# A change to a kernel

A Trainium2 kernel in raw Bass. Each change is traced through the code before it is run; then its result is given, and at the end why.

## The inputs

From the reference program:

~~~python
D_MODEL = 1024
BATCH = 1
SEQ = 512
DEPTH = 1
NORM_EPS = 1e-6
D_FF = 2816
MACARON_WEIGHT = 0.5
DN_HEADS = 4
DN_HEAD_DIM = 128
DN_WIDTH = DN_HEADS * DN_HEAD_DIM
DN_CONV = 4
DN_CHUNK = 64
MB_HEADS = 8
MB_HEAD_DIM = 64
MB_WIDTH = MB_HEADS * MB_HEAD_DIM
MB_BLOCK = 256
MB_TOPK = 3
MB_QBLOCK = 64
ALIBI_MAX_BIAS = 8.0
PROJ_WIDTH = 4 * DN_WIDTH + 2 * DN_HEADS + 3 * MB_WIDTH + 2 * D_MODEL
kernel_name = "hybrid_deltanet_moba_macaron"
_drawn_inputs = setup_inputs
def setup_inputs(seed: int = 0) -> dict:
    key = jax.random.key(seed)
    ks = jax.random.split(key, 24)
    f32 = jnp.float32
    def dense(k, fan_in, fan_out):
        return jax.random.normal(k, (DEPTH, fan_in, fan_out), f32) * fan_in ** -0.5
    def gain(k, n):
        return 1.0 + 0.02 * jax.random.normal(k, (DEPTH, n), f32)
    x = jax.random.normal(ks[0], (BATCH, SEQ, D_MODEL), f32)
    dt = jnp.exp(jax.random.uniform(ks[9], (DEPTH, DN_HEADS), f32, math.log(1e-3), math.log(1e-1)))
    dn_dt_bias = dt + jnp.log(-jnp.expm1(-dt))
    dn_a_log = jnp.log(jax.random.uniform(ks[10], (DEPTH, DN_HEADS), f32, 1.0, 16.0))
    return {
        'x': x,
        'ffn1_pre_w': gain(ks[1], D_MODEL),
        'ffn1_w_gate': dense(ks[2], D_MODEL, D_FF),
        'ffn1_w_up': dense(ks[3], D_MODEL, D_FF),
        'ffn1_w_down': dense(ks[4], D_FF, D_MODEL),
        'ffn1_post_w': gain(ks[5], D_MODEL),
        'mix_pre_w': gain(ks[6], D_MODEL),
        'w_in': dense(ks[7], D_MODEL, PROJ_WIDTH),
        'dn_conv_w': jax.random.normal(ks[8], (DEPTH, DN_CONV, 3 * DN_WIDTH), f32) * DN_CONV ** -0.5,
        'dn_a_log': dn_a_log,
        'dn_dt_bias': dn_dt_bias,
        'dn_norm_w': gain(ks[11], DN_HEAD_DIM),
        'w_branch_dn': dense(ks[12], DN_WIDTH, D_MODEL),
        'w_branch_mb': dense(ks[13], MB_WIDTH, D_MODEL),
        'w_out': dense(ks[14], D_MODEL, D_MODEL),
        'mix_post_w': gain(ks[15], D_MODEL),
        'ffn2_pre_w': gain(ks[16], D_MODEL),
        'ffn2_w_gate': dense(ks[17], D_MODEL, D_FF),
        'ffn2_w_up': dense(ks[18], D_MODEL, D_FF),
        'ffn2_w_down': dense(ks[19], D_FF, D_MODEL),
        'ffn2_post_w': gain(ks[20], D_MODEL),
    }
def setup_inputs(seed=0):
    import zlib
    import numpy as np
    out = dict(_drawn_inputs(seed))
    spreads = {}
    factors = {'ffn1_pre_w': 2.938,
     'ffn1_post_w': 4.31,
     'dn_norm_w': 4.343,
     'mix_post_w': 11.205,
     'ffn2_pre_w': 19.487,
     'ffn2_post_w': 36.607}
    for name, (base, spread) in spreads.items():
        noise = np.random.default_rng([zlib.crc32(name.encode()), seed]).standard_normal(out[name].shape)
        drawn = base * np.exp(spread * noise) if base else spread * noise
        out[name] = jnp.asarray(drawn.astype(out[name].dtype))
    for name, factor in factors.items():
        out[name] = (out[name] * factor).astype(out[name].dtype)
    return out
~~~

## The kernel

This version passes the check below. Parts that the changes do not touch are left out, as marked.

~~~python
from contextlib import ExitStack
import concourse.bass as bass
from concourse import mybir
F32 = mybir.dt.float32
F32R = mybir.dt.float32r
ALU = mybir.AluOpType
ACT = mybir.ActivationFunctionType
AX = mybir.AxisListType
P = 128
T, D, FF = 512, 1024, 2816
NT, NK, NF = T // P, D // P, FF // P
H, HD = 4, 128
C = 64
MH, MD = 8, 64
EPS = 1e-6
DNW, MBW = H * HD, MH * MD
COL_Z = 3 * DNW
COL_BA = COL_Z + DNW
COL_MBQ = COL_BA + 2 * H
COL_MBV = COL_MBQ + 2 * MBW
COL_GDN = COL_MBV + MBW
COL_GMB = COL_GDN + D
RING = 4
AHEAD = 2
N_FFN = 3 * NF
S_QKV = N_FFN
S_SIDE = S_QKV + 12
S_GATE = S_SIDE + 16
S_BRANCH = S_GATE + 16
S_OUT = S_BRANCH + NK
S_FFN2 = S_OUT + NK
N_SLABS = S_FFN2 + N_FFN
SIDE = ([("qk", j, COL_MBQ + j * P) for j in range(4)] + [("z", j, COL_Z + j * P) for j in range(4)]
        + [("qk", j, COL_MBQ + j * P) for j in range(4, 8)] + [("v", j, COL_MBV + j * P) for j in range(4)])
N_UNITS = MH * NT
STEPS = [[] for _ in range(64)]
for _m in range(N_UNITS + 3):
    STEPS[6 + _m * (58 - 6) // (N_UNITS + 3)].append(_m)
SQUARES = {9: 0, 11: 1, 13: 2, 16: 3}
DN_CLOSE = {19 + t: t for t in range(4)}
MB_CLOSE = {29: (0, 1), 30: (2,), 31: (3,)}
BRANCH_BANKS = (6, 0)
ROW_BANKS = (5, 2, 4, 3)
LEVELS = 6
FINS = (0, NF, NF + NK)
KB = 1024
TURNED = [(i, hf) for hf in range(2) for i in range(2)] + [(i, hf) for i in (2, 3) for hf in range(2)]
SEMAPHORES = """slab_hi slab_lo slab_used const_in const_made ffn_silu ffn_act
split_hi split_lo y_ready y_square y_root y_inverse y_scaled x_done x_square x_root x_inverse h_done
h_turned hT_hi hT_lo wpost_in wpre_in wpre_first x_kept x_back ba_hi ba_lo ba_summed ba_kept ba_ready convw_ready convw_done
exp_b exp_a beta_sum beta_ready dt_added dt_neg dt_min exp_t ln_t relu_t g_sum g_ready a_exp a_neg sums_ready
gc_ready last_diff decay_tok beta_exp chunk_decay
conv_start conv_tap conv_done qkv_done sq_made sq_summed qk_root qk_inverse qk_scale iv_split sel_made qk_rows qk_done
vT_ready v_done z_done mbqk_done mbvT_done mbv_turned mbv_done
gb_ready diff_made eg_made qdec_done neg_made pos_made decay_row decay_col kk_ready qk_ready amat_done
dec_masked attn_done kT_ready kbe_done kdec_done
level_made turned_0 x0_made xc_made y_mat q_ready q_copied dy_ready dx_ready x_mat x_blocks
wt_ready wt_done u_ready u_done
ws_ready vnew_done kv_ready s_done o_ready o_done o_square o_sum o_root o_inverse o_scaled
oT_ready o_gated oT_hi oT_lo
s_ready s_biased s_max p_done pT_ready pT_copied pv_ready p_inverse mb_done gate_kept
gate_dn gate_mb merge_dn merge_mb merge_done out_done""".split()
def hybrid_layer(nc, x_in, ffn, w_in, conv_w, a_log, dt_bias, dn_norm_w, w_dn, w_mb, w_out, norms, out):
    ctx = ExitStack()
    with ctx:
        sem = {n: ctx.enter_context(nc.semaphore(n)) for n in SEMAPHORES}
        raw_in = [ctx.enter_context(nc.semaphore(f"raw_in{i}")) for i in range(RING)]
        x_in_sem = [ctx.enter_context(nc.semaphore(f"x_in{i}")) for i in range(NT)]
        base = nc.sbuf_base + (-nc.sbuf_base) % 32
        def at(name, kb, shape, dt=F32):
            return nc.alloc_sbuf_tensor_at(name, shape, dt, offset=base + int(kb * KB))
# ... lines 72 to 74 left out
        hT_hi = at("hT_hi", 48, [P, NK, T], F32R)
        hT_lo = at("hT_lo", 64, [P, NK, T], F32R)
# ... lines 77 to 84 left out
        one_col = at("one_col", 103.5, [P, 8, 8])
# ... lines 86 to 90 left out
        warm = at("warm", 104.53125, [P, 1])
        eps4 = at("eps4", 104.5625, [P, 1])
        y_ss = at("y_ss", 104.625, [P, 3, NT])
        y_rt = at("y_rt", 104.6875, [P, 3, NT])
        y_iv = at("y_iv", 104.75, [P, 3, NT])
        x_ss = at("x_ss", 104.8125, [P, 3, NT])
        x_rt = at("x_rt", 104.875, [P, 3, NT])
        x_iv = at("x_iv", 104.9375, [P, 3, NT])
        dtb = at("dtb", 105, [P, H])
        alog = at("alog", 105.03125, [P, H])
        nega = at("nega", 105.0625, [P, H])
        nega2 = at("nega2", 105.09375, [P, H])
        qscale = at("qscale", 105.125, [8, 1])
        sel = at("sel", 105.15625, [8, 8], F32R)
        wba_raw = at("wba_raw", 105.25, [P, NK, 8])
        wba_hi = at("wba_hi", 105.5, [P, NK, 8], F32R)
        wba_lo = at("wba_lo", 105.75, [P, NK, 8], F32R)
        small = at("small", 206, [P, 28, NT * H])
        a_hi = at("a_hi", 182, [P, RING, T], F32R)
        a_lo = at("a_lo", 190, [P, RING, T], F32R)
        x = at("x", 106, [P, NT, D])
        hnat = at("hnat", 122, [P, 2, D])
        junk = at("junk", 130, [P, D])
        fact = at("fact", 134, [P, NF * T])
        silu = at("silu", 178, [P, 2, T])
        scaled = at("scaled", 178, [P, D])
        state = at("state", 80, [P, H * HD])
        vnew = at("vnew", 82, [P, T])
        wq = at("wq", 106, [P, NT, H, 2 * P])
        attnT = at("attnT", 122, [P, NT, T])
        kdec = at("kdec", 130, [P, NT, T])
        qkT = at("qkT", 138, [P, 2 * H, T])
        v = at("v", 154, [P, NT, DNW])
        zT = at("zT", 162, [P, H, T])
        mbqk = at("mbqk", 170, [P, 8, T])
        mbv = at("mbv", 186, [P, NT, MBW])
        cacc = at("cacc", 194, [P, 2, T])
        sq = at("sq", 198, [P, 2, T])
        qk_rt = at("qk_rt", 84, [8, T])
        qk_iv = at("qk_iv", 86, [8, T])
        baT = at("baT", 86, [2 * H, T])
        iv_hi = at("iv_hi", 92, [8, T], F32R)
        iv_lo = at("iv_lo", 94, [8, T], F32R)
        vT = at("vT", 88, [P, 2, T])
        amat = at("amat", 194, [P, 2 * H, P])
        cmat = at("cmat", 198, [P, 2 * H, P])
        x_bd = at("x_bd", 84, [P, 2 * H, P])
        x_c = at("x_c", 88, [P, 2 * H, C])
        y_c = at("y_c", 90, [P, 2 * H, C])
        q_c = at("q_c", 92, [P, 2 * H, C])
        mbvT = at("mbvT", 94, [P, T])
        probT = at("probT", 84, [P, 2, T])
        logit = at("logit", 88, [P, 3, T])
        omb = at("omb", 106, [P, NT, MBW])
# ... lines 145 to 154 left out
        x_keep = nc.dram_tensor("x_keep", (T, D), F32, kind="Internal").ap()
        ps = ctx.enter_context(nc.psum_tensor("ps", [P, 8, T], F32))
        (BETA0, BETA1, BETA, DTA, DTN, DTM, EXPT, LNT, RELU, GSUM, G, GC, LASTD, DECT, EGC, BEG,
         CD0, CD1, OSS, ORT, OIV) = range(21)
        PM, PS, PI = 21, 23, 25
        def row(r, n=1):
            return small[:, r:r + n, :].rearrange("p a b -> p (a b)")
        def row_th(r):
            return small[:, r, :].rearrange("p (t h) -> p t h", h=H)
        def heads(ap):
            return ap.rearrange("p (h d) -> p h d", h=H)
        def per_head(r, t, n=1):
            return small[:, r, t * H:(t + n) * H].unsqueeze(2).to_broadcast([P, n * H, HD])
        def over(ap, n):
            return ap.unsqueeze(1).to_broadcast([P, n, ap.shape[-1]])
        def banks(b, n=2):
            return ps[:, b:b + n, :].rearrange("p b (h d) -> p (b h) d", d=P)
        def ybank(i):
            return 2 * i
        def wait_y(eng, st, i):
            if i < NT - 1:
                eng.wait_ge(sem["y_ready"], st * (NT - 1) + i + 1)
            else:
                eng.wait_ge(sem["slab_used"], (S_QKV, S_FFN2, N_SLABS)[st])
        def slab(first, j, i=0):
            return first + j + 4 * i, (first + j) % RING, (first + j) // RING + i
        block = ctx.enter_context(nc.Block())
        @block.sync
        def _(sp):
            def load(number, slot, src, dst=None):
                if dst is None:
                    dst, src = (a.rearrange("p (h n) -> p h n", h=2) for a in (raw[:, slot, :], src))
                m = dst.shape[1] // 2
                for hf in range(2):
                    sp.dma_start(dst[:, hf * m:(hf + 1) * m, :], src[:, hf * m:(hf + 1) * m, :]).then_inc(raw_in[slot], 16)
            def free(number, first=False):
                if not first:
                    sp.wait_ge(sem["slab_lo"], number - RING + 1)
            def col_tile(w, col):
                return w[:, bass.ds(col, P)].rearrange("(k p) n -> p k n", p=P)
            def k_view(slot, k=NK):
                return raw[:, slot, :].rearrange("p (k n) -> p k n", k=k)
            def ffn_loads(f, s0):
                wg, wu, wd = ffn[f]
                def pair(i, first=False):
                    for j in range(4):
                        if first and 0 < j < 3:
                            load_x(j + 1)
                        s, slot, _ = slab(s0, j, i)
                        free(s, first)
                        load(s, slot, col_tile((wg, wu)[j % 2], (2 * i + j // 2) * P), k_view(slot))
# ... lines 206 to 208 left out
                def down(j, i=0):
                    s, slot, _ = slab(s0 + 2 * NF, j, i)
                    free(s)
                    load(s, slot, wd[bass.ds((j + 4 * i) * P, P), :])
# ... lines 213 to 217 left out
            def load_x(i):
                sp.dma_start(x[:, i, :], x_in[i * P:(i + 1) * P, :]).then_inc(x_in_sem[i], 16)
# ... lines 220 to 246 left out
            sp.wait_ge(sem["out_done"], 16 * NT)
        def split_hi(act, number, slot, use, first=False):
            act.wait_ge(raw_in[slot], 32 * (use + 1))
            if not first:
                act.wait_ge(sem["slab_used"], number - RING + 1)
            act.activation(w_hi[:, slot, :], raw[:, slot, :], ACT.Copy).then_inc(sem["slab_hi"], 1)
        def split_lo(dve, number, slot, use):
            dve.wait_ge(sem["slab_hi"], number + 1)
            dve.tensor_tensor(w_lo[:, slot, :], raw[:, slot, :], w_hi[:, slot, :].bitcast(F32),
                              ALU.subtract).then_inc(sem["slab_lo"], 1)
        @block.gpsimd
        def _(pool):
            def const(ins):
                const.n += 1
                ins.then_inc(sem["const_made"], 1)
                pool.wait_ge(sem["const_made"], const.n)
# ... lines 263 to 298 left out
                                         pattern=[[2 * b, P // (2 * b)], [0, b]], channel_multiplier=-1))
            const(pool.iota(alibi[:], pattern=[[1, T]], base=-(T - P), channel_multiplier=-1,
                            allow_small_or_imprecise_dtypes=True))
            const(pool.affine_select(out=alibi[:], in_=alibi[:], compare_op=ALU.is_ge, fill=-1e30,
                                     base=T - P, pattern=[[-1, T]], channel_multiplier=1))
            assert const.n == N_CONST, const.n
            pool.wait_ge(sem["h_done"], NT)
            pool.dma_start(wpre[:], norms[1][0].partition_broadcast(P)).then_inc(sem["wpre_in"], 16)
            pool.wait_ge(sem["h_done"], 2 * NT)
            pool.dma_start(x_keep.rearrange("(t p) d -> p t d", p=P), x[:]).then_inc(sem["x_kept"], 16)
            for j in range(8):
                pool.wait_ge(sem["qkv_done"], j + 1)
                if j >= 2:
                    pool.wait_ge(sem["sq_summed"], j - 1)
                pool.tensor_tensor(sq[:, j % 2, :], qkT[:, j, :], qkT[:, j, :], ALU.mult).then_inc(sem["sq_made"], 1)
            for pair in range(2):
                for l in range(LEVELS):
                    pool.wait_ge(sem["amat_done"], pair + 1)
                    if l == 1:
                        pool.wait_ge(sem["turned_0"], pair + 1)
                        pool.wait_ge(sem["x0_made"], pair + 1)
                    elif l > 1:
                        pool.wait_ge(sem["q_ready"], 5 * pair + l - 1)
                    pool.tensor_tensor(cmat[:], amat[:], over(level[:, l, :], 2 * H), ALU.mult).then_inc(sem["level_made"], 1)
            pool.wait_ge(sem["pv_ready"], MH)
            pool.dma_start(wpost[:], norms[1][1].partition_broadcast(P)).then_inc(sem["wpost_in"], 16)
            pool.wait_ge(sem["merge_done"], NK)
            pool.dma_start(wpre[:], norms[2][0].partition_broadcast(P)).then_inc(sem["wpre_in"], 16)
            pool.wait_ge(sem["x_kept"], 16)
            pool.wait_ge(sem["slab_used"], S_OUT)
            pool.dma_start(x[:], x_keep.rearrange("(t p) d -> p t d", p=P)).then_inc(sem["x_back"], 16)
# ... lines 330 to 332 left out
        def _(act):
            A = act.activation
            ahead = [0]
            def hi_next(first=False):
                if ahead[0] < N_SLABS:
                    s, slot, use = slab(ahead[0], 0)
                    split_hi(act, s, slot, use, first)
                    ahead[0] += 1
            def post(st, i):
                y = ps[:, ybank(i):ybank(i) + 2, :]
                wait_y(act, st, i)
                if st or i:
                    act.wait_ge(sem["y_square"], st * NT + i)
                act.wait_ge(sem["x_square"], min((st + 1) * NT + i, 3 * NT))
                A(junk[:].rearrange("p (a b) -> p a b", a=2), y, ACT.Square, accum_out=y_ss[:, st, i:i + 1]).then_inc(sem["y_square"], 1)
                act.wait_ge(sem["y_square"], st * NT + i + 1)
                k = 1.0 if st == 1 else 4.0
                A(y_rt[:, st, i:i + 1], y_ss[:, st, i:i + 1], ACT.Sqrt, scale=k / D,
                  bias=(eps1 if st == 1 else eps4)[:]).then_inc(sem["y_root"], 1)
            def pre(st, i):
                if st:
# ... lines 354 to 364 left out
            def turned(st, i, hf):
                act.wait_ge(sem["h_turned"], (st * NT + i) * 2 + hf + 1)
                A(hT_hi[:, 4 * hf:4 * hf + 4, i * P:(i + 1) * P],
                  ps[:, ybank(i) + hf, :].rearrange("p (k n) -> p k n", k=4), ACT.Copy).then_inc(sem["hT_hi"], 1)
            def boundary(post_st, pre_st):
                for i in range(NT):
# ... lines 371 to 385 left out
            def split_act(hi, src, k, used=None):
                if used is not None:
                    act.wait_ge(sem["slab_used"], used)
                A(hi[:, k % RING, :], src, ACT.Copy).then_inc(sem["split_hi"], 1)
            def ffn_stage(f, s0):
                def tile(i, j):
                    if isinstance(i, int) and i == j == 0:
                        ahead[0] = s0 + RING
                    else:
                        for q in range(2):
                            split_hi(act, *slab(s0, AHEAD + 2 * j + q, i))
                    act.wait_ge(sem["slab_used"], s0 + 4 * i + 2 * j + 1)
                    if not (isinstance(i, int) and i == 0 and f == 0):
                        act.wait_ge(sem["ffn_act"], f * NF + 2 * i + j - 1)
                    A(silu[:, j, :], ps[:, 2 * j, :], ACT.Silu).then_inc(sem["ffn_silu"], 1)
                for j in range(2):
                    tile(0, j)
                with act.Fori(1, NF // 2 - 1) as i:
                    for j in range(2):
                        tile(i, j)
                if f == 0:
                    act.wait_ge(sem["const_in"], 16 * N_ROWS)
                    A(wba_hi[:], wba_raw[:], ACT.Copy).then_inc(sem["ba_hi"], 1)
                    A(sel[:], ident[0:8, 0:8], ACT.Copy).then_inc(sem["sel_made"], 1)
                    A(nega[:], alog[:], ACT.Exp).then_inc(sem["a_exp"], 1)
                tile(NF // 2 - 1, 0)
                act.wait_ge(sem["ffn_act"], f * NF + NF - 2)
                split_act(a_hi, fact[:, 0:T], 0)
                tile(NF // 2 - 1, 1)
                act.wait_ge(sem["ffn_act"], (f + 1) * NF)
                s1 = s0 + 2 * NF
                def step(j, i=0):
                    k = j + 4 * i
                    if not isinstance(k, int) or k + AHEAD < NF:
                        split_hi(act, *slab(s1, j + AHEAD, i))
                    act.wait_ge(sem["slab_used"], s1 + k - 2)
                    A(a_hi[:, (j + 1) % RING, :], fact[:, bass.ds((k + 1) * T, T)], ACT.Copy).then_inc(sem["split_hi"], 1)
                step(0)
                with act.Fori(0, (NF - 2) // 4 - 1) as i:
                    for j in range(1, 5):
                        step(j, i)
                for k in range(NF - 5, NF - 1):
                    step(k)
                ahead[0] = s1 + NF
# ... lines 430 to 435 left out
            def finish_qkv(j):
                act.wait_ge(sem["conv_done"], j + 1)
                if j >= 10:
                    act.wait_ge(sem["vT_ready"], j - 9)
                dst = qkT[:, j, :] if j < 8 else vT[:, j % 2, :]
                A(dst, cacc[:, j % 2, :], ACT.Silu).then_inc(sem["qkv_done"], 1)
            ab = ps[:, 4, 0:NT * 8].rearrange("p (t c) -> p t c", c=8)
            for j in range(12):
                if j >= 2:
                    hi_next()
                if j:
                    finish_qkv(j - 1)
                act.wait_ge(sem["slab_used"], S_QKV + j + 1)
                if j >= 2:
                    act.wait_ge(sem["qkv_done"], j - 1)
                A(cacc[:, j % 2, :], ps[:, j % 4, :], ACT.Copy, scale=convw[:, 3, j:j + 1]).then_inc(sem["conv_start"], 1)
                if j == 3:
                    act.wait_ge(sem["ba_summed"], 1)
                    A(baT[:], ps[0:2 * H, 5, :], ACT.Copy).then_inc(sem["ba_kept"], 1)
                if j == 5:
                    act.wait_ge(sem["ba_ready"], 1)
                    A(row_th(BETA0), ab[:, :, 0:H], ACT.Exp, scale=-1.0).then_inc(sem["exp_b"], 1)
                if j == 6:
                    act.wait_ge(sem["dt_min"], 1)
                    A(row(EXPT), row(DTM), ACT.Exp).then_inc(sem["exp_t"], 1)
                    act.wait_ge(sem["exp_t"], 1)
                    A(row(LNT), row(EXPT), ACT.Ln, bias=1.0).then_inc(sem["ln_t"], 1)
                if j == 10:
                    act.wait_ge(sem["qk_scale"], 1)
                    A(iv_hi[:], qk_iv[:], ACT.Copy).then_inc(sem["iv_split"], 1)
                if j == 9:
                    act.wait_ge(sem["sq_summed"], 8)
                    A(qk_rt[:], ps[0:8, 5, :], ACT.Sqrt, bias=eps1[0:8, :]).then_inc(sem["qk_root"], 1)
            finish_qkv(11)
            act.wait_ge(sem["beta_ready"], 1)
# ... lines 471 to 475 left out
            def side_post(n):
                kind, j, _ = SIDE[n]
                act.wait_ge(sem["slab_used"], S_SIDE + n + 1)
                y = ps[:, n % 2, :]
                if kind == "qk":
                    A(mbqk[:, j, :], y, ACT.Copy, scale=(float(MD) ** -0.5 if j < 4 else 1.0)).then_inc(sem["mbqk_done"], 1)
                elif kind == "z":
                    A(zT[:, j, :], y, ACT.Silu).then_inc(sem["z_done"], 1)
                else:
                    if j:
                        act.wait_ge(sem["mbv_turned"], j)
                    A(mbvT[:], y, ACT.Copy).then_inc(sem["mbvT_done"], 1)
            def side(f):
                if f % 2 == 0:
                    hi_next()
                elif f > 2:
                    side_post(f // 2 - 1)
            side(0)
            side(1)
            for pair in range(2):
# ... lines 496 to 507 left out
                for l in range(1, LEVELS):
# ... lines 509 to 511 left out
                    if n > 1:
                        act.wait_ge(sem["dy_ready"], n - 1)
                        act.wait_ge(sem["dx_ready"], 4 * pair + min(l - 1, 4))
                    A(q_c[:], ps[:, 4, :].rearrange("p (e d) -> p e d", d=C), ACT.Copy).then_inc(sem["q_copied"], 1)
                    side(f + 2 + 2 * l)
                side(f + 13)
                side(f + 14)
                for q in range(2):
                    t = 2 * pair + q
                    act.wait_ge(sem["wt_ready"], t + 1)
                    dst = wq[:, t, :, :].rearrange("p h (c d) -> p h c d", d=C)[:, :, 0:4:3, :]
                    A(dst, ps[:, 2 + q, :].rearrange("p (h c d) -> p h c d", h=H, c=2), ACT.Copy).then_inc(sem["wt_done"], 1)
            side_post(15)
            def gate_post(g):
                act.wait_ge(sem["slab_used"], S_GATE + g + 1)
                A(gates[g][:], ps[:, g % 2, :], ACT.Copy).then_inc(sem["gate_kept"], 1)
            def units(g):
                for m in STEPS[g]:
                    if 2 <= m < N_UNITS + 2:
                        w = ((m - 2) % NT + 1) * P
                        act.wait_ge(sem["pT_ready"], m - 1)
                        A(probT[:, m % 2, 0:w], ps[:, 7, 0:w], ACT.Copy).then_inc(sem["pT_copied"], 1)
                    if m < N_UNITS:
                        w = (m % NT + 1) * P
                        act.wait_ge(sem["s_max"], m + 1)
                        A(logit[:, m % 3, 0:w], logit[:, m % 3, 0:w], ACT.Exp, bias=row(PM, 2)[:, m:m + 1],
                          accum_out=row(PS, 2)[:, m:m + 1]).then_inc(sem["p_done"], 1)
            for f in range(32):
# ... lines 540 to 544 left out
                if f < 16 and f % 2 == 1:
                    c = f // 2
                    r, ro = slice(c % 2 * C, (c % 2 + 1) * C), slice((1 - c % 2) * C, (2 - c % 2) * C)
                    act.wait_ge(sem["o_ready"], c + 1)
                    A(v[r, c // 2, :], ps[ro, 2 + c % 2, :], ACT.Copy).then_inc(sem["o_done"], 1)
                units(2 * f + 1)
                if f in SQUARES:
# ... lines 552 to 561 left out
                if f in DN_CLOSE:
                    t = DN_CLOSE[f]
                    act.wait_ge(sem["o_gated"], t + 1)
                    A(odn_hi[:, :, t * P:(t + 1) * P], prod[:, t % 2, :].rearrange("p (k n) -> p k n", k=4),
                      ACT.Copy).then_inc(sem["oT_hi"], 1)
                for t in MB_CLOSE.get(f, ()):
                    act.wait_ge(sem["oT_ready"], NT + t + 1)
                    A(omb_hi[:, :, t * P:(t + 1) * P], ps[:, 2 + t, :].rearrange("p (k n) -> p k n", k=4),
                      ACT.Copy).then_inc(sem["oT_hi"], 1)
            gate_post(15)
            def split_merged(k):
                act.wait_ge(sem["merge_done"], max(k + 1, 4))
                split_act(m_hi, merged[:, k * T:(k + 1) * T], k, S_OUT + k - 3 if k >= RING else None)
# ... lines 575 to 591 left out
        def _(dve):
            ahead = [0]
            def lo_next():
                if ahead[0] < N_SLABS:
                    split_lo(dve, *slab(ahead[0], 0))
                    ahead[0] += 1
# ... lines 598 to 624 left out
            def turned(st, i, hf):
                dve.wait_ge(sem["hT_hi"], st * NT * 2 + TURNED.index((i, hf)) + 1)
                dst = (slice(None), slice(4 * hf, 4 * hf + 4), slice(i * P, (i + 1) * P))
                dve.tensor_tensor(hT_lo[dst], ps[:, ybank(i) + hf, :].rearrange("p (k n) -> p k n", k=4),
                                  hT_hi[dst].bitcast(F32), ALU.subtract).then_inc(sem["hT_lo"], 1)
            def boundary(post_st, pre_st):
                for i in range(NT):
# ... lines 632 to 646 left out
            def split_act(hi, lo, src, n, slot):
                dve.wait_ge(sem["split_hi"], n)
                dve.tensor_tensor(lo[:, slot, :], src, hi[:, slot, :].bitcast(F32), ALU.subtract).then_inc(sem["split_lo"], 1)
            def ffn_stage(f, s0):
                def tile(i, j):
                    if not (isinstance(i, int) and i == j == 0):
                        for q in range(2):
                            split_lo(dve, *slab(s0, AHEAD + 2 * j + q, i))
                    n = f * NF + 2 * i + j + 1
                    dve.wait_ge(sem["ffn_silu"], n)
                    dve.wait_ge(sem["slab_used"], s0 + 4 * i + 2 * j + 2)
                    dve.tensor_tensor(fact[:, bass.ds((2 * i + j) * T, T)], silu[:, j, :], ps[:, 2 * j + 1, :],
                                      ALU.mult).then_inc(sem["ffn_act"], 1)
                for j in range(2):
                    tile(0, j)
                with dve.Fori(1, NF // 2 - 1) as i:
                    for j in range(2):
                        tile(i, j)
                first = FINS[2 * f]
                if f == 0:
                    dve.wait_ge(sem["ba_hi"], 1)
                    dve.wait_ge(sem["convw_ready"], 1)
                    dve.tensor_copy(convw[:].rearrange("p k j -> p (k j)"), ps[:, 7, 0:48]).then_inc(sem["convw_done"], 1)
                    dve.tensor_tensor(wba_lo[:], wba_raw[:], wba_hi[:].bitcast(F32), ALU.subtract).then_inc(sem["ba_lo"], 1)
                tile(NF // 2 - 1, 0)
                split_act(a_hi, a_lo, fact[:, 0:T], first + 1, 0)
                tile(NF // 2 - 1, 1)
                s1 = s0 + 2 * NF
                def step(j, i=0):
                    k = j + 4 * i
                    if not isinstance(k, int) or k + AHEAD < NF:
                        split_lo(dve, *slab(s1, j + AHEAD, i))
                    split_act(a_hi, a_lo, fact[:, bass.ds((k + 1) * T, T)], first + k + 2, (j + 1) % RING)
                step(0)
                with dve.Fori(0, (NF - 2) // 4 - 1) as i:
                    for j in range(1, 5):
                        step(j, i)
                for k in range(NF - 5, NF - 1):
                    step(k)
                ahead[0] = s1 + NF
# ... lines 687 to 689 left out
            def v_heads(h):
                dve.wait_ge(sem["vT_ready"], h + 1)
                dve.wait_ge(sem["beta_ready"], 1)
                dve.tensor_tensor(v[:, :, h * HD:(h + 1) * HD], ps[:, 6 + h % 2, :].rearrange("p (t d) -> p t d", d=HD),
                                  row_th(BETA)[:, :, h:h + 1].to_broadcast([P, NT, HD]), ALU.mult).then_inc(sem["v_done"], 1)
# ... lines 695 to 708 left out
            def decays():
                dve.wait_ge(sem["relu_t"], 1)
                dve.wait_ge(sem["ln_t"], 1)
                dve.tensor_tensor(row(GSUM), row(RELU), row(LNT), ALU.add).then_inc(sem["g_sum"], 1)
                dve.wait_ge(sem["g_sum"], 1)
                dve.wait_ge(sem["a_neg"], 1)
                dve.tensor_tensor(row_th(G), row_th(GSUM), nega2[:].unsqueeze(1).to_broadcast([P, NT, H]), ALU.mult).then_inc(sem["g_ready"], 1)
# ... lines 716 to 719 left out
                    dve.wait_ge(sem["qk_root"], 1)
                    dve.reciprocal(qk_iv[:], qk_rt[:]).then_inc(sem["qk_inverse"], 1)
                    dve.wait_ge(sem["qk_inverse"], 1)
                    dve.tensor_scalar(qk_iv[:], qk_iv[:], qscale[:, 0:1], None, ALU.mult).then_inc(sem["qk_scale"], 1)
                dve.wait_ge(sem["conv_start"], j + 1)
# ... lines 725 to 727 left out
                                             ALU.add).then_inc(sem["conv_done" if k == 3 else "conv_tap"], 1)
                    if k < 3:
                        dve.wait_ge(sem["conv_tap"], 2 * j + k)
# ... lines 731 to 740 left out
                    dve.wait_ge(sem["iv_split"], 1)
                    dve.tensor_tensor(iv_lo[:], qk_iv[:], iv_hi[:].bitcast(F32), ALU.subtract).then_inc(sem["iv_split"], 1)
                    v_heads(0)
                    v_heads(1)
            def side(f):
                if f % 2 == 0:
                    lo_next()
                if f in (29, 31):
                    keep_mbv(f // 2 - 14)
            def keep_mbv(j):
                dve.wait_ge(sem["mbv_turned"], j + 1)
                dve.tensor_copy(mbv[:, :, j * P:(j + 1) * P], ps[:, 7, :].rearrange("p (t d) -> p t d", d=P)).then_inc(sem["mbv_done"], 1)
            def qk_norm(j):
                dve.wait_ge(sem["qk_rows"], j + 1)
                dve.tensor_tensor(qkT[:, j, :], qkT[:, j, :], ps[:, ROW_BANKS[j % 4], :], ALU.mult).then_inc(sem["qk_done"], 1)
# ... lines 756 to 843 left out
            def mb_out(h):
                dve.wait_ge(sem["p_done"], h * NT + NT)
                dve.reciprocal(row(PI, 2)[:, h * NT:(h + 1) * NT], row(PS, 2)[:, h * NT:(h + 1) * NT]).then_inc(sem["p_inverse"], 1)
                dve.wait_ge(sem["p_inverse"], h + 1)
                dve.wait_ge(sem["pv_ready"], h + 1)
                dve.wait_ge(sem["o_ready"], 4)
                dve.tensor_tensor(omb[:, :, h * MD:(h + 1) * MD], ps[:, 6, 0:NT * MD].rearrange("p (t d) -> p t d", d=MD),
                                  row(PI, 2)[:, h * NT:(h + 1) * NT].unsqueeze(2).to_broadcast([P, NT, MD]),
                                  ALU.mult).then_inc(sem["mb_done"], 1)
# ... lines 853 to 867 left out
            for f in range(32):
# ... lines 869 to 875 left out
                if f < 16 and f % 2 == 0:
# ... lines 877 to 882 left out
                    else:
                        dve.wait_ge(sem["ws_ready"], c)
                        dve.tensor_tensor(vnew[r, :], v[r, t, :], ps[r, 2 + hf, :], ALU.subtract).then_inc(sem["vnew_done"], 1)
                elif f < 15:
                    dve.wait_ge(sem["kv_ready"], c + 1)
# ... lines 888 to 908 left out
                if f in DN_CLOSE:
# ... lines 910 to 919 left out
                    dve.tensor_tensor(odn_lo[:, :, t * P:(t + 1) * P], heads(prod[:, t % 2, :]),
                                      odn_hi[:, :, t * P:(t + 1) * P].bitcast(F32), ALU.subtract).then_inc(sem["oT_lo"], 1)
                for t in MB_CLOSE.get(f, ()):
                    dve.wait_ge(sem["oT_hi"], NT + t + 1)
                    dve.tensor_tensor(omb_lo[:, :, t * P:(t + 1) * P], heads(ps[:, 2 + t, :]),
                                      omb_hi[:, :, t * P:(t + 1) * P].bitcast(F32), ALU.subtract).then_inc(sem["oT_lo"], 1)
            def split_merged(k):
                split_act(m_hi, m_lo, merged[:, k * T:(k + 1) * T], FINS[1] + k + 1, k % RING)
# ... lines 928 to 951 left out
        def _(pe):
            def products(out, pairs, first=True, last=True):
                n = len(pairs)
                for k, (s_hi, s_lo, m_hi, m_lo) in enumerate(pairs):
                    pe.matmul(out, s_hi, m_hi, start=first and k == 0, stop=False)
                    pe.matmul(out, s_hi, m_lo, start=False, stop=False)
                    mm = pe.matmul(out, s_lo, m_hi, start=False, stop=last and k == n - 1)
                return mm
            def kslice(slot, k):
                return w_hi[:, slot, k * P:(k + 1) * P], w_lo[:, slot, k * P:(k + 1) * P]
            def project(bank, slot):
                return products(ps[:, bank, :], [(*kslice(slot, k), hT_hi[:, k, :], hT_lo[:, k, :]) for k in range(NK)])
            def turn(st, i):
                if st == i == 0:
                    pe.wait_ge(sem["const_made"], 4)
                pe.wait_ge(sem["h_done"], st * NT + i + 1)
                for hf in range(2):
                    for k in range(4):
                        mm = pe.transpose(ps[:, ybank(i) + hf, k * P:(k + 1) * P],
                                          hnat[:, i % 2, (4 * hf + k) * P:(4 * hf + k + 1) * P], ident[:])
                    mm.then_inc(sem["h_turned"], 1)
            def opening(st, s0):
                for m in range(2):
                    cs = slice(m * 2 * P, (m + 1) * 2 * P)
                    for q in range(4):
                        s, slot, _ = slab(s0, q)
                        pe.wait_ge(sem["slab_lo"], s + 1)
                        for hf in range(2):
                            if q == 0:
                                pe.wait_ge(sem["hT_lo"], 2 * st * NT + (2 * (hf + 1) if m == 0 else 2 * NT))
                            mm = products(ps[:, q, cs], [(*kslice(slot, k), hT_hi[:, k, cs], hT_lo[:, k, cs])
                                                         for k in range(4 * hf, 4 * hf + 4)], hf == 0, hf == 1)
                        if m:
                            mm.then_inc(sem["slab_used"], 1)
                        elif q % 2 == 0:
                            turn(st, 2 + q // 2)
            def tile_product(a, a_slot, w_slot, i, first, last):
                ts = slice(i * P, (i + 1) * P)
                for hf in range(2):
                    cs = slice(hf * T, (hf + 1) * T)
                    mm = products(ps[:, ybank(i) + hf, :],
                                  [(a[0][:, a_slot, ts], a[1][:, a_slot, ts], w_hi[:, w_slot, cs], w_lo[:, w_slot, cs])],
                                  first, last)
                return mm
            def contract(a, s, w_slot, a_slot, n):
                pe.wait_ge(sem["split_lo"], n)
                pe.wait_ge(sem["slab_lo"], s + 1)
                for i in range(NT):
                    mm = tile_product(a, a_slot, w_slot, i, False, False)
                mm.then_inc(sem["slab_used"], 1)
# ... lines 1002 to 1015 left out
            def ffn_stage(f, s0):
                def tile(i, j):
                    for q, name in enumerate(("ffn_silu", "ffn_act")):
                        s, slot, _ = slab(s0, 2 * j + q, i)
                        pe.wait_ge(sem["slab_lo"], s + 1)
                        pe.wait_ge(sem[name], f * NF + 2 * i + j - 1)
                        project(2 * j + q, slot).then_inc(sem["slab_used"], 1)
                with pe.Fori(1, NF // 2) as i:
                    for j in range(2):
                        tile(i, j)
                s1, n, a = s0 + 2 * NF, FINS[2 * f] + 1, (a_hi, a_lo)
                s, slot, _ = slab(s1, 0)
                pe.wait_ge(sem["split_lo"], n)
                pe.wait_ge(sem["slab_lo"], s + 1)
                if f == 0:
                    pe.wait_ge(sem["convw_done"], 1)
                for i in (2, 3, 0, 1):
                    if i < 2:
                        pe.wait_ge(sem["ffn_act"], (f + 1) * NF - 1 + i)
                    mm = tile_product(a, 0, slot, i, True, False)
                mm.then_inc(sem["slab_used"], 1)
                with pe.Fori(0, (NF - 5) // 4) as i:
                    for j in range(1, 5):
                        contract(a, *slab(s1, j, i)[:2], j % RING, n + j + 4 * i)
                for k in range((NF - 5) // 4 * 4 + 1, NF - 4):
                    contract(a, *slab(s1, k)[:2], k % RING, n + k)
                contract_last(a, s1, NF - 4, n + NF - 4, 1 if f == 0 else None)
            turn(0, 0)
            turn(0, 1)
            opening(0, 0)
            pe.wait_ge(sem["const_in"], 16 * N_ROWS)
            pe.transpose(ps[:, 7, 0:48], convw_rows[:], ident[0:48, 0:48]).then_inc(sem["convw_ready"], 1)
            ffn_stage(0, 0)
            def sum_squares(j):
                pe.wait_ge(sem["sq_made"], j + 1)
                pe.matmul(ps[0:8, 5, :], one_col[:, j, :], sq[:, j % 2, :], start=j == 0, stop=j == 7).then_inc(sem["sq_summed"], 1)
            def turn_v(h):
                pe.wait_ge(sem["qkv_done"], 8 + h + 1)
                if h >= 2:
                    pe.wait_ge(sem["v_done"], h - 1)
                for t in range(NT):
                    mm = pe.transpose(ps[:, 6 + h % 2, t * P:(t + 1) * P], vT[:, h % 2, t * P:(t + 1) * P], ident[:])
                mm.then_inc(sem["vT_ready"], 1)
            def half_slab(first, f, quarter=None):
                s, slot, _ = slab(first, f // 2)
                ks = range(4 * (f % 2), 4 * (f % 2) + 4)
                if quarter is not None:
                    ks = ks[2 * quarter:2 * quarter + 2]
                if ks[0] == 0:
                    pe.wait_ge(sem["slab_lo"], s + 1)
                mm = products(ps[:, f // 2 % 2, :], [(*kslice(slot, k), hT_hi[:, k, :], hT_lo[:, k, :]) for k in ks],
                              ks[0] == 0, ks[-1] == NK - 1)
                if ks[-1] == NK - 1:
                    mm.then_inc(sem["slab_used"], 1)
            opening(1, S_QKV)
            pe.wait_ge(sem["ba_lo"], 1)
            products(ps[0:2 * H, 5, :], [(wba_hi[:, k, :], wba_lo[:, k, :], hT_hi[:, k, :], hT_lo[:, k, :])
                                         for k in range(NK)]).then_inc(sem["ba_summed"], 1)
            for j in range(4, 12):
                s, slot, _ = slab(S_QKV, j)
                pe.wait_ge(sem["slab_lo"], s + 1)
                pe.wait_ge(sem["conv_done"], j - 3)
                project(j % 4, slot).then_inc(sem["slab_used"], 1)
                if j == 4:
                    pe.wait_ge(sem["ba_kept"], 1)
                    for t in range(NT):
                        mm = pe.transpose(ps[:, 4, t * 8:(t + 1) * 8], baT[:, t * P:(t + 1) * P], ident[0:8, 0:8])
                    mm.then_inc(sem["ba_ready"], 1)
                if j == 8:
                    pe.wait_ge(sem["const_made"], N_CONST)
                    pe.wait_ge(sem["g_ready"], 1)
                    for n, m in enumerate((upper[:], same[:], half[:, 0, :], half[:, 1, :])):
                        mm = pe.matmul(ps[:, 4, 64 + n * 16:80 + n * 16], m, row(G), start=True, stop=True)
                    mm.then_inc(sem["sums_ready"], 1)
                if 5 <= j < 10:
                    for n in range(2 * (j - 5) if j < 8 else j - 2, 2 * (j - 4) if j < 8 else j - 1):
                        sum_squares(n)
                if j >= 10:
                    turn_v(j - 10)
            POSTED = {"qk": "mbqk_done", "z": "z_done", "v": "mbvT_done"}
            def side(f):
                n = f // 2
                if f % 2 == 0:
                    if n < 2:
                        pe.wait_ge(sem["conv_done"], 9 + n)
                    else:
                        kind, j, _ = SIDE[n - 2]
                        pe.wait_ge(sem[POSTED[kind]], j + 1)
                half_slab(S_SIDE, f)
                if f in (28, 30):
                    turn_mbv(f // 2 - 14)
            def turn_mbv(j):
                pe.wait_ge(sem["mbvT_done"], j + 1)
                if j:
                    pe.wait_ge(sem["mbv_done"], j)
                else:
                    pe.wait_ge(sem["attn_done"], 2)
                for t in range(NT):
                    mm = pe.transpose(ps[:, 7, t * P:(t + 1) * P], mbvT[:, t * P:(t + 1) * P], ident[:])
                mm.then_inc(sem["mbv_turned"], 1)
            def four(out_bank, lhsT, rhs, transpose=False):
                for h in range(H):
                    hs = slice(h * HD, (h + 1) * HD)
                    if transpose:
                        mm = pe.transpose(ps[:, out_bank, hs], lhsT(h, hs), ident[:])
                    else:
                        mm = pe.matmul(ps[:, out_bank, hs], lhsT(h, hs), rhs(h, hs), start=True, stop=True)
                return mm
            def columns(bank, lhsT, rhs):
                for e in range(2 * H):
                    for r in (slice(0, C), slice(C, P)):
                        mm = pe.matmul(ps[r, bank, e * C:(e + 1) * C], lhsT(e, r), rhs(e, r), start=True, stop=True)
                return mm
            def qk_row(j):
                one = sel[:, j:j + 1].to_broadcast([8, P])
                bank = ROW_BANKS[j % 4]
                pe.matmul(ps[:, bank, :], one, iv_hi[:], start=True, stop=False)
                pe.matmul(ps[:, bank, :], one, iv_lo[:], start=False, stop=True).then_inc(sem["qk_rows"], 1)
            side(0)
            pe.wait_ge(sem["iv_split"], 2)
            pe.wait_ge(sem["sel_made"], 1)
            qk_row(0)
            pe.wait_ge(sem["conv_done"], 11)
            qk_row(1)
            side(1)
            pe.wait_ge(sem["chunk_decay"], 1)
            qk_row(2)
            pe.wait_ge(sem["conv_done"], 12)
            qk_row(3)
            turn_v(2)
            turn_v(3)
            for j in range(4, 8):
                pe.wait_ge(sem["qk_done"], j - 3)
                qk_row(j)
            for pair in range(2):
                f = 2 + 15 * pair
                tiles = [(2 * pair + q, q, slice((2 * pair + q) * P, (2 * pair + q + 1) * P)) for q in range(2)]
                side(f)
                pe.wait_ge(sem["qk_done"], 8)
                if pair:
                    pe.wait_ge(sem["wt_done"], 2)
# ... lines 1157 to 1197 left out
            def scores(m):
                h, i = divmod(m, NT)
                r = slice((h % 2) * MD, (h % 2 + 1) * MD)
                if m:
                    pe.wait_ge(sem["s_biased"], m)
                pe.matmul(ps[:, 5, 0:(i + 1) * P], mbqk[r, h // 2, i * P:(i + 1) * P],
                          mbqk[r, 4 + h // 2, 0:(i + 1) * P], start=True, stop=True).then_inc(sem["s_ready"], 1)
            def turn_p(m):
                i = m % NT
                pe.wait_ge(sem["p_done"], m + 1)
                if m:
                    pe.wait_ge(sem["pT_copied"], m)
                for j in range(i + 1):
                    mm = pe.transpose(ps[:, 7, j * P:(j + 1) * P], logit[:, m % 3, j * P:(j + 1) * P], ident[:])
                mm.then_inc(sem["pT_ready"], 1)
            def times_v(m):
                h, i = divmod(m, NT)
                pe.wait_ge(sem["pT_copied"], m + 1)
                if i == 0 and h:
                    pe.wait_ge(sem["mb_done"], h)
                for j in range(i + 1):
                    mm = pe.matmul(ps[:, 6, i * MD:(i + 1) * MD], probT[:, m % 2, j * P:(j + 1) * P],
                                   mbv[:, j, h * MD:(h + 1) * MD], start=j == 0, stop=j == i)
                if i == NT - 1:
                    mm.then_inc(sem["pv_ready"], 1)
            def units(g):
                for m in STEPS[g]:
                    if m == 0:
                        pe.wait_ge(sem["mbqk_done"], 8)
                        pe.wait_ge(sem["mbv_done"], 4)
                    if m < N_UNITS:
                        scores(m)
                    if m >= 3:
                        times_v(m - 3)
                    if 2 <= m < N_UNITS + 2:
                        turn_p(m - 2)
# ... lines 1234 to 1283 left out
            for n in range(NK):
# ... lines 1285 to 1295 left out
                pe.wait_ge(sem["oT_lo"], 2 * NT)
                products(ps[:, b + 1, :], [(*kslice(slot, 4 + k), omb_hi[:, k, :], omb_lo[:, k, :]) for k in range(4)]).then_inc(sem["slab_used"], 1)
            for k in range(NK - RING):
                s, slot, _ = slab(S_OUT, k)
# ... lines 1300 to 1304 left out
                for i in (1, 2, 3, 0):
                    if i in (3, 0):
                        pe.wait_ge(sem["merge_mb"], NK - 1 if i else NK)
                    mm = tile_product((m_hi, m_lo), 0, slot, i, True, False)
                mm.then_inc(sem["slab_used"], 1)
# ... lines 1310 to 1312 left out
N_ROWS = 5
N_CONST = 4 + 1 + 3 + 3 + 3 + 1 + 8 + 2 + 1 + 3 * LEVELS + 2
_INS = ["x", "ffn1_pre_w", "ffn1_w_gate", "ffn1_w_up", "ffn1_w_down", "ffn1_post_w", "mix_pre_w", "w_in",
        "dn_conv_w", "dn_a_log", "dn_dt_bias", "dn_norm_w", "w_branch_dn", "w_branch_mb", "w_out", "mix_post_w",
        "ffn2_pre_w", "ffn2_w_gate", "ffn2_w_up", "ffn2_w_down", "ffn2_post_w"]
def build(nc, a, out):
    hybrid_layer(nc, a["x"],
                 [(a["ffn1_w_gate"], a["ffn1_w_up"], a["ffn1_w_down"]), (a["ffn2_w_gate"], a["ffn2_w_up"], a["ffn2_w_down"])],
                 a["w_in"], a["dn_conv_w"], a["dn_a_log"], a["dn_dt_bias"], a["dn_norm_w"],
                 a["w_branch_dn"], a["w_branch_mb"], a["w_out"],
                 [(a["ffn1_pre_w"], a["ffn1_post_w"]), (a["mix_pre_w"], a["mix_post_w"]), (a["ffn2_pre_w"], a["ffn2_post_w"])],
                 out)
def kernel(**inputs):
# ... lines 1326 to 1331 left out
    for name in _INS:
        arr = _np.ascontiguousarray(inputs[name])
        arrays[f"in_{name}_dram"] = arr
        args[name] = nc.dram_tensor(f"in_{name}_dram", arr.shape, _mybir.dt.from_np(arr.dtype), kind="ExternalInput").ap()[0]
    out = nc.dram_tensor("out_0_dram", (1, T, D), F32, kind="ExternalOutput").ap()[0]
# ... lines 1337 to 1340 left out
~~~

## The check

Each version is built for the chip and then run in the instruction-level simulator with its race detector on. The run must end, and the outputs must be finite and agree with the reference within bounds. A version can fail by a data race, a semaphore race, a deadlock, NaN or inf, wrong values, a read of memory that it has not written, or a refusal by the build. The simulator fills memory that was never written with NaN and refuses most reads of bytes that still belong to an earlier tile.

## Change 1, to the kernel above

~~~diff
--- before.py
+++ after.py
@@ -50,7 +50,7 @@
 h_turned hT_hi hT_lo wpost_in wpre_in wpre_first x_kept x_back ba_hi ba_lo ba_summed ba_kept ba_ready convw_ready convw_done
 exp_b exp_a beta_sum beta_ready dt_added dt_neg dt_min exp_t ln_t relu_t g_sum g_ready a_exp a_neg sums_ready
 gc_ready last_diff decay_tok beta_exp chunk_decay
-conv_start conv_tap conv_done qkv_done sq_made sq_summed qk_root qk_inverse qk_scale iv_split sel_made qk_rows qk_done
+conv_start conv_tap conv_done qkv_done sq_made sq_hi_made sq_lo_made sq_summed col_made qk_root qk_inverse qk_scale iv_split sel_made qk_rows qk_done
 vT_ready v_done z_done mbqk_done mbvT_done mbv_turned mbv_done
 gb_ready diff_made eg_made qdec_done neg_made pos_made decay_row decay_col kk_ready qk_ready amat_done
 dec_masked attn_done kT_ready kbe_done kdec_done
@@ -103,6 +103,7 @@
         qscale = at("qscale", 105.125, [8, 1])
         sel = at("sel", 105.15625, [8, 8], F32R)
         wba_raw = at("wba_raw", 105.25, [P, NK, 8])
+        one_col_r = at("one_col_r", 105.25, [P, 8, 8], F32R)
         wba_hi = at("wba_hi", 105.5, [P, NK, 8], F32R)
         wba_lo = at("wba_lo", 105.75, [P, NK, 8], F32R)
         small = at("small", 206, [P, 28, NT * H])
@@ -126,6 +127,8 @@
         mbv = at("mbv", 186, [P, NT, MBW])
         cacc = at("cacc", 194, [P, 2, T])
         sq = at("sq", 198, [P, 2, T])
+        sq_lo = at("sq_lo", 198, [P, 2, T], F32R)
+        sq_hi = at("sq_hi", 202, [P, 2, T], F32R)
         qk_rt = at("qk_rt", 84, [8, T])
         qk_iv = at("qk_iv", 86, [8, T])
         baT = at("baT", 86, [2 * H, T])
@@ -311,6 +314,9 @@
                 if j >= 2:
                     pool.wait_ge(sem["sq_summed"], j - 1)
                 pool.tensor_tensor(sq[:, j % 2, :], qkT[:, j, :], qkT[:, j, :], ALU.mult).then_inc(sem["sq_made"], 1)
+                pool.wait_ge(sem["sq_hi_made"], j + 1)
+                pool.tensor_tensor(sq_lo[:, j % 2, :], sq[:, j % 2, :], sq_hi[:, j % 2, :].bitcast(F32),
+                                   ALU.subtract).then_inc(sem["sq_lo_made"], 1)
             for pair in range(2):
                 for l in range(LEVELS):
                     pool.wait_ge(sem["amat_done"], pair + 1)
@@ -449,9 +455,15 @@
                 if j >= 2:
                     act.wait_ge(sem["qkv_done"], j - 1)
                 A(cacc[:, j % 2, :], ps[:, j % 4, :], ACT.Copy, scale=convw[:, 3, j:j + 1]).then_inc(sem["conv_start"], 1)
+                if 1 <= j <= 8:
+                    act.wait_ge(sem["sq_made"], j)
+                    A(sq_hi[:, (j - 1) % 2, :], sq[:, (j - 1) % 2, :], ACT.Copy).then_inc(sem["sq_hi_made"], 1)
+                if j == 0:
+                    act.wait_ge(sem["ba_lo"], 1)
+                    A(one_col_r[:], one_col[:], ACT.Copy).then_inc(sem["col_made"], 1)
                 if j == 3:
                     act.wait_ge(sem["ba_summed"], 1)
-                    A(baT[:], ps[0:2 * H, 5, :], ACT.Copy).then_inc(sem["ba_kept"], 1)
+                    A(baT[:], ps[0:2 * H, 6, :], ACT.Copy).then_inc(sem["ba_kept"], 1)
                 if j == 5:
                     act.wait_ge(sem["ba_ready"], 1)
                     A(row_th(BETA0), ab[:, :, 0:H], ACT.Exp, scale=-1.0).then_inc(sem["exp_b"], 1)
@@ -1047,8 +1059,11 @@
             pe.transpose(ps[:, 7, 0:48], convw_rows[:], ident[0:48, 0:48]).then_inc(sem["convw_ready"], 1)
             ffn_stage(0, 0)
             def sum_squares(j):
-                pe.wait_ge(sem["sq_made"], j + 1)
-                pe.matmul(ps[0:8, 5, :], one_col[:, j, :], sq[:, j % 2, :], start=j == 0, stop=j == 7).then_inc(sem["sq_summed"], 1)
+                if j == 0:
+                    pe.wait_ge(sem["col_made"], 1)
+                pe.wait_ge(sem["sq_lo_made"], j + 1)
+                pe.matmul(ps[0:8, 5, :], one_col_r[:, j, :], sq_hi[:, j % 2, :], start=j == 0, stop=False)
+                pe.matmul(ps[0:8, 5, :], one_col_r[:, j, :], sq_lo[:, j % 2, :], start=False, stop=j == 7).then_inc(sem["sq_summed"], 1)
             def turn_v(h):
                 pe.wait_ge(sem["qkv_done"], 8 + h + 1)
                 if h >= 2:
@@ -1069,7 +1084,7 @@
                     mm.then_inc(sem["slab_used"], 1)
             opening(1, S_QKV)
             pe.wait_ge(sem["ba_lo"], 1)
-            products(ps[0:2 * H, 5, :], [(wba_hi[:, k, :], wba_lo[:, k, :], hT_hi[:, k, :], hT_lo[:, k, :])
+            products(ps[0:2 * H, 6, :], [(wba_hi[:, k, :], wba_lo[:, k, :], hT_hi[:, k, :], hT_lo[:, k, :])
                                          for k in range(NK)]).then_inc(sem["ba_summed"], 1)
             for j in range(4, 12):
                 s, slot, _ = slab(S_QKV, j)
@@ -1087,8 +1102,8 @@
                     for n, m in enumerate((upper[:], same[:], half[:, 0, :], half[:, 1, :])):
                         mm = pe.matmul(ps[:, 4, 64 + n * 16:80 + n * 16], m, row(G), start=True, stop=True)
                     mm.then_inc(sem["sums_ready"], 1)
-                if 5 <= j < 10:
-                    for n in range(2 * (j - 5) if j < 8 else j - 2, 2 * (j - 4) if j < 8 else j - 1):
+                if j < 10:
+                    for n in {4: (0, 1), 5: (2, 3)}.get(j, (j - 2,)):
                         sum_squares(n)
                 if j >= 10:
                     turn_v(j - 10)
~~~

### Trace

1. The diff, hunk by hunk.
 - SEMAPHORES: adds `sq_hi_made`, `sq_lo_made`, `col_made`.
 - SBUF: `one_col_r` [P,8,8] F32R at 105.25 KB, on `wba_raw`'s bytes.
 - SBUF: `sq_lo` at 198 on `sq`'s bytes, `sq_hi` at 202, both [P,2,T] F32R.
 - Pool queue: after each square, a wait on `sq_hi_made` and a subtract into `sq_lo`, raising `sq_lo_made`.
 - ACT queue, conv loop: for j = 1..8 a wait on `sq_made` and a copy into `sq_hi`; at j = 0 a copy into `one_col_r`; at j = 3 `baT` now reads bank 6.
 - PE, `sum_squares`: waits on `col_made` and `sq_lo_made`, then two F32R matmuls into bank 5.
 - PE: the beta/alpha product goes to bank 6 instead of 5.
 - PE: squares are summed at j = 4 (0, 1), j = 5 (2, 3), then one each at j = 6..9.

2. Bytes of the new tensors. `sq_hi` is 2*512*4 = 4096 bytes, so 202 to 206 KB, ending where `small` starts at 206. `cmat` is 8*128*4 = 4096 bytes at 198, ending at 202. `a_lo` ends at 198. No printed tensor lies in 202 to 206; lines 72 to 74, 77 to 84, 86 to 90 and 145 to 154 are left out, so another overlay there cannot be excluded or assumed. `one_col_r` is 64*4 = 256 bytes, exactly `wba_raw`'s range, and ends at 105.5 where `wba_hi` begins.

3. Is `wba_raw` still read when `one_col_r` is written? Its printed readers are `A(wba_hi[:], wba_raw[:], ...)` on ACT itself and DVE's `wba_lo` subtract, which raises `ba_lo`. The new copy first does `act.wait_ge(sem["ba_lo"], 1)`. The ACT read is covered too, since DVE waited on `ba_hi` before that subtract. PE reads `one_col_r` only after `col_made`. That overlay is ordered.

4. Is the in-place subtract ordered? Pool writes `sq` slot j%2 and raises `sq_made`. ACT waits for that count before reading it into `sq_hi`, then raises `sq_hi_made`, and Pool waits for j + 1 before the subtract. So the Pool write, the ACT read and the Pool overwrite form a chain through completion semaphores. Input and output occupy the same elements in the same order, all in SBUF, so GpSimd has no PSUM operand.

5. Slot reuse. Pool square j >= 2 waits `sq_summed` >= j - 1, meaning the sum of index j - 2 is finished, on the same slot. The increment sits on the second matmul of the pair; by the Trainium skill's TensorE page, matmuls start and complete in program order, so the first is finished too. ACT's `sq_hi` write at iteration j covers index j - 1 and follows `sq_made` >= j, which inherits the same wait. The slots are safe, provided the chain can advance.

6. Can the chain advance? The new ACT waits couple ACT to Pool and, through `sq_summed`, to PE. ACT by iteration:
 - j = 0: `conv_start` 1, then `ba_lo`, then `col_made`.
 - j = 1: `finish_qkv(0)` gives `qkv_done` 1; then `sq_made` >= 1. Pool index 0 needs only `qkv_done` 1. It passes and `sq_hi_made` becomes 1.
 - j = 2: `qkv_done` 2; then `sq_made` >= 2. Pool subtracts index 0 (`sq_hi_made` 1 is there) and squares index 1, with no `sq_summed` wait. It passes and `sq_hi_made` becomes 2.
 - j = 3: `qkv_done` 3; `conv_start` 4; then `sq_made` >= 3. Pool subtracts index 1, then reaches index 2 and executes `pool.wait_ge(sem["sq_summed"], j - 1)` with j = 2, so it needs `sq_summed` >= 1.

7. Who raises `sq_summed` to 1? Only `sum_squares(0)`, called inside PE's `for j in range(4, 12)` loop, now at j = 4. Its own waits are `col_made` 1, raised at ACT j = 0, and `sq_lo_made` 1, raised by Pool. Both can be met. What stands before it on PE's queue at j = 4, in order?
 - `slab_lo` and `conv_done` >= 1, then `project(0, slot)`.
 - `if j == 4: pe.wait_ge(sem["ba_kept"], 1)` and four transposes of `baT`.
 - Only after those, `if j < 10: for n in {4: (0, 1), ...}`.
 So `sum_squares(0)` is behind `ba_kept` >= 1.

8. Who raises `ba_kept`? Only ACT's `A(baT[:], ps[0:2 * H, 6, :], ACT.Copy).then_inc(sem["ba_kept"], 1)` under `if j == 3`. In the new ACT body the block `if 1 <= j <= 8: act.wait_ge(sem["sq_made"], j)` stands before the `if j == 3` block. ACT at j = 3 must therefore see `sq_made` = 3 before it can copy `baT`.

9. The circle: ACT waits `sq_made` >= 3 (value 2); Pool waits `sq_summed` >= 1 (value 0); PE waits `ba_kept` >= 1 (value 0); ACT owns `ba_kept`, one instruction further on. Could any of these be raised elsewhere? `sq_made` comes only from the Pool loop, and the printed `sq_summed` only from `sum_squares`, whose printed calls are all in this loop. A wait held at the head of a queue blocks everything behind it, and the Trainium skill's PSUM page states that the ScalarE and GpSimdE queues are strict FIFO. TensorE's reorder window pulls only LDWEIGHTS ahead, so no matmul of `sum_squares(0)` can pass the `ba_kept` wait. Before the change, ACT had no wait on `sq_made`, so it reached `ba_kept` without PE's sums. The circle is new and depends on no timing.

10. The remaining places, briefly. Bank 6 for the beta/alpha product: `opening(1, S_QKV)` has already waited for `hT_lo` of all four tiles, so the turned data in bank 6 has been consumed; `turn_v(0)` reuses bank 6 at j = 10, after `ba_kept`. Bank 5 then belongs to the squares alone, with `start` on the first matmul only. The column of ones is exact as F32R, and the hi/lo split keeps both parts of the square, so values look sound.

11. Weighing: no earlier data race appears in the printed lines, and the unseen overlay at 202 KB remains unknown. The circular wait in step 9 is met on every schedule, at ACT j = 3, Pool index 2 and PE j = 4, before any q/k norm is formed. The forecast is that the version hangs: ACT, Pool and PE wait on each other for ever.

Verdict before the run: it deadlocks (chance of passing: 2 in 100).

### Result

The version deadlocked.

~~~text
DeadlockException: Deadlock detected!
simulate(): machine quiescent with 29 timeline(s) still parked — deadlock:
  core 0 I-1153: parked on SemWait { wait: SyncWait { sync_type: semaphore, id: 158, ant_name: Some("sq_made"), wait_mode: sem_ge_imm, wait_value: Some(3), wait_reg: None }, receive_overhead_ns: 8 }
  core 0 I-2337: parked on SemWait { wait: SyncWait { sync_type: semaphore, id: 100, ant_name: Some("slab_hi"), wait_mode: sem_ge_imm, wait_value: Some(73), wait_reg: None }, receive_overhead_ns: 7 }
[cut]
~~~

## Trying a fix

Step 9 of the trace found this circle. The parked wait on `sq_made` for 3 is ACT's at j = 3. The wait on `slab_hi` for 73 is DVE's for slab 72, which ACT would split at j = 4. The `baT` copy has to precede ACT's `sq_made` wait.

~~~diff
--- before.py
+++ after.py
@@ -456,7 +456,4 @@
                     act.wait_ge(sem["qkv_done"], j - 1)
                 A(cacc[:, j % 2, :], ps[:, j % 4, :], ACT.Copy, scale=convw[:, 3, j:j + 1]).then_inc(sem["conv_start"], 1)
-                if 1 <= j <= 8:
-                    act.wait_ge(sem["sq_made"], j)
-                    A(sq_hi[:, (j - 1) % 2, :], sq[:, (j - 1) % 2, :], ACT.Copy).then_inc(sem["sq_hi_made"], 1)
                 if j == 0:
                     act.wait_ge(sem["ba_lo"], 1)
@@ -465,4 +462,7 @@
                     act.wait_ge(sem["ba_summed"], 1)
                     A(baT[:], ps[0:2 * H, 6, :], ACT.Copy).then_inc(sem["ba_kept"], 1)
+                if 1 <= j <= 8:
+                    act.wait_ge(sem["sq_made"], j)
+                    A(sq_hi[:, (j - 1) % 2, :], sq[:, (j - 1) % 2, :], ACT.Copy).then_inc(sem["sq_hi_made"], 1)
                 if j == 5:
                     act.wait_ge(sem["ba_ready"], 1)
~~~

ACT now raises `ba_kept` before it asks for `sq_made` 3, so PE at j = 4 reaches sums 0 and 1 and Pool goes on. For j = 4 to 8, ACT needs `sq_summed` j - 2, which PE supplies no later than its iteration j - 1, from copies ACT has already made. No count changes. The risk left is an unseen overlay at 202 KB or a left-out wait on DVE, which outweighs any doubt over the order. Chance of passing: 85 in 100.

The patched version passed the check.

The run confirms that reordering ACT's waits cures the circle; nothing was run on a chip. All of the change stays; the sums still follow PE's `ba_kept` wait, and no other printed place shows the slip. The `baT` copy need not be what moves: calling PE's sums 0 and 1 ahead of its `ba_kept` wait would open the circle too. Dropping Pool's wait on `sq_summed` would not do, since that wait guards the reuse of the `sq` slots. "no later than its iteration j - 1" is false for ACT j = 4 and 5: `sq_summed` 2 and 3 come in PE's iterations 4 and 5.

## Why change 1 failed

The rule, that a blocked wait holds what follows on its own queue, comes from the code's order of waits and the Trainium skill's FIFO statement for ScalarE and GpSimdE; PE's matmuls keep program order. In the passing kernel ACT had no wait on `sq_made`, so `ba_kept` did not depend on the sums. A chip would hang too, by the same circle of semaphores (not run).

The trace in hindsight. Steps 6 to 9 decided it, and their circle holds. Step 9's "one instruction further on" is too short: the `sq_hi` copy and the wait on `ba_summed` also stand between ACT's `sq_made` wait and the `baT` copy. Step 2 left open whether left-out tensors lie in 202 to 206 KB. The patched version keeps the same tensors and passes, so in the simulator no overlay there was reported as a fault, while nothing is settled for a chip. No second fault showed.

To carry over. When a wait is added to one queue ahead of an increment, follow the chain of waits it now rests on, through every queue, and check that no increment the chain needs stands behind a wait on that same increment.
